# A change to a kernel

A Trainium2 kernel in Tile. Each change is traced through the code before it is run; then its result is given, and at the end why.

## The inputs

From the reference program:

~~~python
D_MODEL = 1024
BATCH = 1
SEQ = 1024
DEPTH = 1
CHUNK = 64
HEAD_DIM = 64
N_HEADS_A = 8
N_HEADS_B = 8
WIDTH_A = N_HEADS_A * HEAD_DIM
WIDTH_B = N_HEADS_B * HEAD_DIM
LEFT_CHUNKS = 8
BAND = (LEFT_CHUNKS + 1) * CHUNK
REL_CLIP = 256
N_REL = 2 * REL_CLIP + 1
SB_BLOCK = 128
D_FF = -(-8 * D_MODEL // (3 * 256)) * 256
IN_COLS = 3 * WIDTH_A + 3 * WIDTH_B + 2 * D_MODEL
DEEPNORM_ALPHA = (2 * DEPTH) ** 0.25
DEEPNORM_BETA = (8 * DEPTH) ** -0.25
LN_EPS = 1e-5
kernel_name = "hybrid_chunk_relbias_stickbreaking_deepnorm"
_drawn_inputs = setup_inputs
def setup_inputs(seed: int = 0) -> dict:
    key = jax.random.key(seed)
    ks = jax.random.split(key, 16)
    D = D_MODEL
    x = jax.random.normal(ks[0], (BATCH, SEQ, D), jnp.float32)
    w_in = jax.random.normal(ks[1], (DEPTH, D, IN_COLS), jnp.float32) * D ** -0.5
    col_scale = jnp.concatenate([
        jnp.ones((2 * WIDTH_A,)), jnp.full((WIDTH_A,), DEEPNORM_BETA),
        jnp.ones((2 * WIDTH_B,)), jnp.full((WIDTH_B,), DEEPNORM_BETA),
        jnp.ones((2 * D,))]).astype(jnp.float32)
    w_in = w_in * col_scale
    b_gate = 0.01 * jax.random.normal(ks[2], (DEPTH, 2 * D), jnp.float32)
    rel_bias = 0.1 * jax.random.normal(ks[3], (DEPTH, N_HEADS_A, N_REL), jnp.float32)
    w_proj_a = jax.random.normal(ks[4], (DEPTH, WIDTH_A, D), jnp.float32) * WIDTH_A ** -0.5
    w_proj_b = jax.random.normal(ks[5], (DEPTH, WIDTH_B, D), jnp.float32) * WIDTH_B ** -0.5
    w_out = jax.random.normal(ks[6], (DEPTH, D, D), jnp.float32) * (D ** -0.5 * DEEPNORM_BETA)
    ln1_g = 1.0 + 0.02 * jax.random.normal(ks[7], (DEPTH, D), jnp.float32)
    ln1_b = 0.02 * jax.random.normal(ks[8], (DEPTH, D), jnp.float32)
    w_ffn_in = jax.random.normal(ks[9], (DEPTH, D, 2 * D_FF), jnp.float32) * D ** -0.5
    w_ffn_out = jax.random.normal(ks[10], (DEPTH, D_FF, D), jnp.float32) * (D_FF ** -0.5 * DEEPNORM_BETA)
    ln2_g = 1.0 + 0.02 * jax.random.normal(ks[11], (DEPTH, D), jnp.float32)
    ln2_b = 0.02 * jax.random.normal(ks[12], (DEPTH, D), jnp.float32)
    return {"x": x, "w_in": w_in, "b_gate": b_gate, "rel_bias": rel_bias,
            "w_proj_a": w_proj_a, "w_proj_b": w_proj_b, "w_out": w_out,
            "ln1_g": ln1_g, "ln1_b": ln1_b, "w_ffn_in": w_ffn_in,
            "w_ffn_out": w_ffn_out, "ln2_g": ln2_g, "ln2_b": ln2_b}
def setup_inputs(seed=0):
    import zlib
    import numpy as np
    out = dict(_drawn_inputs(seed))
    spreads = {}
    factors = {'b_gate': 64.0,
     'rel_bias': 8.0,
     'w_proj_a': 3.309,
     'ln1_g': 2.749,
     'ln1_b': 2.86,
     'ln2_g': 7.991,
     'ln2_b': 8.159}
    for name, (base, spread) in spreads.items():
        noise = np.random.default_rng([zlib.crc32(name.encode()), seed]).standard_normal(out[name].shape)
        drawn = base * np.exp(spread * noise) if base else spread * noise
        out[name] = __import__('jax').numpy.asarray(drawn.astype(out[name].dtype))
    for name, factor in factors.items():
        out[name] = (out[name] * factor).astype(out[name].dtype)
    return out
~~~

## The kernel

This version passes the check below. Parts that the changes do not touch are left out, as marked.

~~~python
from contextlib import ExitStack
import numpy as np
import concourse.bacc as _bacc
import concourse.bass as bass
import concourse.tile as tile
from concourse import bass_utils, mybir
from concourse.masks import make_identity
from concourse._compat import with_exitstack
F32 = mybir.dt.float32
F32R = mybir.dt.float32r
AF = mybir.ActivationFunctionType
ALU = mybir.AluOpType
PSUM = bass.MemoryType.PSUM
DRAM = bass.MemoryType.DRAM
P = 128
S = 1024
D = 1024
KT = D // P
DH = 64
N_PAIR = 4
N_REL = 513
D_FF = 2816
NF = D_FF // P
ALPHA = 2.0 ** 0.25
EPS = 1e-5
BIG = 1e30
HW = 512
LO, HI = slice(0, HW), slice(HW, 2 * HW)
LAG = 2
LEAD = ((6, 8, 9, 9, 10, 10, 11, 11, 12, 12, 13, 13), (7, 8, 9, 9, 10, 10, 11, 11, 12, 12, 13, 14))
FILL = (18, 18, 18, 18, 18, 18, 18, 34, 38, 38, 38, 38, 39, 37, 38, 38)
AHEAD = 8
SLOTS = dict(bw=9, pt=4, yt=3, qs=2, kh=2, kl=2, v=2, gt=3, kp=4, op=8, xt=16)
BANKS = dict(mm=2, sc=2, tr=3, pv=1)
@with_exitstack
def hybrid_trunk_kernel(ctx: ExitStack, tc, x, xt, w_first, w_v, w_in, b_gate, rel_bias, w_proj,
                        w_out, ln1_g, ln1_b, ln1_gb, w_ffn_in, w_ffn_out, ln2_g, ln2_b, out):
    nc = tc.nc
    cst = ctx.enter_context(tc.tile_pool(name="cst", bufs=1))
    sml = ctx.enter_context(tc.tile_pool(name="sml", bufs=4))
    ps = ctx.enter_context(tc.tile_pool(name="ps", bufs=1, space=PSUM))
    dr = ctx.enter_context(tc.tile_pool(name="dr", bufs=1, space=DRAM))
    pool = ctx.enter_context(tc.tile_pool(name="slots", bufs=1))
    def slot(tag, name, dtype=F32):
        return pool.tile([P, 1024], dtype, tag=tag, name=name, bufs=SLOTS[tag])
    turn_of = {}
    def cycle(tags, name, dtype=F32):
        turn_of[tags] = turn_of.get(tags, -1) + 1
        return slot(tags[turn_of[tags] % len(tags)], name, dtype)
    QKV = ("qs", "kh", "kl", "v")
    def bank(tag, name):
        return ps.tile([P, HW], F32, tag=tag, name=name, bufs=BANKS[tag])
    def dram(name, n):
        return [dr.tile([P, 1024], F32, name=f"{name}{i}") for i in range(n)]
    mm = nc.tensor.matmul
    tr = nc.tensor.transpose
    dma = nc.sync.dma_start
    ident = cst.tile([P, P], F32, name="ident")
    make_identity(nc, ident)
    neghalf = cst.tile([P, 1], F32, name="neghalf")
    nc.gpsimd.memset(neghalf, -0.5)
    bg = cst.tile([P, 16], F32, name="bg")
    q_dr = [dr.tile([2 * P, S], F32, name=f"q_dr{i}") for i in range(8)]
    k_dr = [dr.tile([2 * P, S], F32, name=f"k_dr{i}") for i in range(8)]
    v_dr = [dr.tile([P, 8192], F32, name=f"v_dr{i}") for i in range(2)]
    y_dr = dram("y_dr", 8)
    g_dr = dram("g_dr", 16)
    m_dr = dram("m_dr", 8)
    n1_dr = dram("n1_dr", 8)
    GROUPS = ((0, 5), (5, 11))
    ORDER = (1, 2, 5, 3, 6, 7, 4)
    s_dr = [{p: dr.tile([P, (q1 - q0) * 1024], F32, name=f"s_dr{g}_{p}") for p in ORDER}
            for g, (q0, q1) in enumerate(GROUPS)]
    rel_dr = dr.tile([8, 896], F32, name="rel_dr")
    def split(dst_h, dst_l, src):
        return (nc.scalar.copy(dst_h, src),
                nc.vector.tensor_tensor(dst_l, src, dst_h.bitcast(F32), ALU.subtract))
    def mm3(acc, pairs):
        n = len(pairs)
        i = 0
        for lh, ll, rh, rl in pairs:
            mm(acc, lh, rh, start=(i == 0), stop=False)
            mm(acc, lh, rl, start=False, stop=False)
            i += 1
            mm(acc, ll, rh, start=False, stop=(i == n))
    def prep_left(W, nm, src, tag="op", raw="gt"):
        L = W["L"] = slot(raw, f"wL{nm}")
        dma(L, src)
        W["hl"] = split_w(L, f"wl{nm}", tag)
    def split_w(raw, nm, tag):
        h = slot(tag, f"{nm}h", F32R)
        l = slot(tag, f"{nm}l", F32R)
        split(h, l, raw)
        return h, l
    def prep_right(W, nm, src, tag, tag_a=None, swap=False):
        W["R"] = slot("gt", f"wR{nm}")
        dma(W["R"], src)
        right_sums_b(W, nm, tag)
        right_sums_a(W, nm, tag_a or tag, swap)
    def right_sums_b(W, nm, tag):
        sub = ALU.subtract
        L, R = W["L"], W["R"]
        ta = slot("kp", f"ta{nm}")
        tb = slot("kp", f"tb{nm}")
        nc.vector.tensor_tensor(ta[:, LO], R[:, LO], L[:, LO], sub)
        nc.vector.tensor_tensor(tb[:, LO], R[:, HI], ta[:, LO], sub)
        nc.vector.tensor_tensor(tb[:, HI], L[:, HI], tb[:, LO], sub)
        W["hb"] = split_w(tb, f"wb{nm}", tag)
        W["ta"] = ta
    def right_sums_a(W, nm, tag, swap=False):
        R, ta = W["R"], W["ta"]
        a, b = (LO, HI) if swap else (HI, LO)
        nc.vector.tensor_tensor(ta[:, HI], R[:, a], R[:, b], ALU.subtract)
        W["ha"] = split_w(ta, f"wa{nm}", tag)
    def prep_last(W, nm, tag):
        c = slot(tag, f"wc{nm}", F32R)
        split(c[:, LO], c[:, HI], W["R"][:, HI])
        W["c"] = c
    def product(acc, W, ops, p, first):
# ... lines 120 to 127 left out
        for kt in range(4):
            ks = slice(kt * P, (kt + 1) * P)
            rh, rl = ops[p][kt]
            for i, (lw, rx) in enumerate(((wh, rh), (wh, rl), (wl, rh))):
                mm(acc, lw[:, ks], rx, start=(first and kt == i == 0),
                   stop=(kt == 3 and i == 2), skip_group_check=not first)
    added = []
    def pair_steps(nm, W, ops, c, done, xtag="mm"):
        st = {}
        def begin(key, tag, p):
            st[key] = bank(tag, f"{key}{nm}")
            product(st[key], W, ops, p, True)
        def add(dst, src):
            added[:] = [nc.vector.tensor_tensor(dst, src, dst, ALU.add)]
        def p1():
            begin("sx", xtag, 1)
            nc.scalar.copy(c("11"), st["sx"])
        def p2():
            begin("sy", "sc", 2)
            add(c("11"), st["sy"])
            done("11", None)
        def p6():
            product(st["sx"], W, ops, 6, False)
            nc.scalar.copy(c("12"), st["sx"])
        def p5():
            begin("sz", "sc", 5)
            nc.scalar.copy(c("22"), st["sz"])
        def p7():
            product(st["sx"], W, ops, 7, False)
            add(c("22"), st["sx"])
            done("22", None)
        def p3():
            product(st["sz"], W, ops, 3, False)
            add(c("12"), st["sz"])
            done("12", None)
        def p4():
            product(st["sx"], W, ops, 4, False)
            done("21", st["sx"])
        return [p1, p2, p6, p5, p7, p3, p4]
    work = []
    for br in range(2):
        for i in range(4):
            work.append(("qk", br * 4 + i, br * 12 + i, br * 12 + 4 + i))
    V_AT = 5
    work.insert(V_AT, ("v",))
    N_GATE, N_SQUASHED = 5, 4
    work += [("g", j, 24 + j, 32 + j) for j in range(N_GATE)]
    Wa = [dict() for _ in work]
    def left(i):
        prep_left(Wa[i], f"p{i}", w_in[work[i][2]])
    def right(i):
        prep_right(Wa[i], f"p{i}", w_in[work[i][3]], "op")
        prep_last(Wa[i], f"p{i}", "kp")
# ... lines 181 to 183 left out
        for nm in ("s24", "s13"):
# ... lines 185 to 189 left out
    def x_part(k, cs):
        return xraw[k][:, cs]
    warm = cst.tile([P, 256], F32, name="warm")
    nc.vector.memset(warm, 0.0)
    warm_ps = bank("mm", "warm")
    for _ in range(4):
        mm(warm_ps[:, 0:256], warm[:, 0:P], warm, start=True, stop=True)
    xh, xl = [], []
    for k in range(KT):
# ... lines 199 to 202 left out
    def x_in(ks, cs):
        for k in ks:
            dma(xraw[k][:, cs], xt[int(cs == HI), k])
    def split_x(k, cs):
        return split(xh[k][:, cs], xl[k][:, cs], x_part(k, cs))
    def in_order(instructions):
        for ins in instructions:
            tc.keep_in_program_order(ins)
# ... lines 211 to 222 left out
    def s_sums(kt):
        a_lo, a_hi, b_lo, b_hi = (x_part(k, cs) for k in (kt, kt + 4) for cs in (LO, HI))
        s24 = slot("kp", f"s24_{kt}")
        put = nc.vector.tensor_tensor
        put(b_hi, a_hi, b_hi, ALU.add)
        put(s24[:, LO], b_hi, a_lo, ALU.subtract)
        put(s24[:, HI], b_lo, s24[:, LO], ALU.subtract)
        put(b_lo, a_lo, a_hi, ALU.subtract)
        split(*sops["s24", kt], s24)
    def s13_split(kt, cs, src):
        split(*(t[:, cs] for t in sops["s13", kt]), x_part(kt + 4, src))
    def s_op(nm, half):
        return [tuple(t[:, half] for t in sops[nm, kt]) for kt in range(4)]
# ... lines 236 to 239 left out
    def small_inputs():
        rel_sb = cycle(QKV, "rel_sb")[0:8, 0:896]
        rel_in = cycle(QKV, "rel_in")[0:8, 0:N_REL]
        nc.gpsimd.dma_start(rel_in, rel_bias)
        nc.gpsimd.tensor_copy(rel_sb[:, 383:896], rel_in[:, ::-1])
        nc.gpsimd.tensor_copy(rel_sb[:, 0:383], rel_in[:, 512:513].to_broadcast([8, 383]))
        nc.gpsimd.dma_start(rel_dr, rel_sb)
        dma(bg, b_gate)
    def store_hl(d, hi, lo):
        parts = d.rearrange("(p n) c -> n p c", n=2)
        for n, t in enumerate((hi.bitcast(F32), lo)):
            dma(parts[n], t)
    def project_plain(i):
        pair = work[i][1]
        accs = {(side, half.start): bank("pv" if side and half == HI else "tr",
                                         f"plain{side}_{half.start}")
                for half in (LO, HI) for side in range(2)}
        def part(side, half, k, first, last):
            o = (k // 2 % 2) * HW + side * 2 * P + (k % 2) * P
            wh, wl = (t[:, o:o + P] for t in w0hl[k // 4])
            for n, (lw, rx) in enumerate(((wh, xh), (wh, xl), (wl, xh))):
                mm(accs[side, half.start], lw, rx[k][:, half], start=(first and n == 0),
                   stop=(last and n == 2))
        for k in range(KT):
# ... lines 264 to 268 left out
        def take():
            for side, (scale, d) in enumerate(((-0.125, q_dr), (1.0, k_dr))):
                h = cycle(("qs", "kl"), f"hi{side}_{i}", F32R)
                t = cycle(("qs", "kl"), f"lo{side}_{i}")
                for half in (LO, HI):
                    acc = accs[side, half.start]
                    nc.scalar.activation(h[:, half], acc, AF.Copy, scale=scale)
                    nc.vector.scalar_tensor_tensor(t[:, half], acc, scale,
                                                   h[:, half].bitcast(F32),
                                                   ALU.mult, ALU.subtract)
                store_hl(d[pair], h, t)
        return take
    def project(i):
        kind, pair = work[i][:2]
        tl = {}
        def tile_of(side):
            if side not in tl:
                tl[side] = cycle(("qs", "kl") if i < 3 and side == "1" else QKV, f"c{side}_{i}")
            return tl[side]
        def c(name):
            return tile_of(name[1])[:, (LO, HI)[int(name[0]) - 1]]
        def out_qk(side):
            scale = (-0.125 if pair < 4 else 0.125) if side == "1" else 1.0
            t = tl[side]
            h = cycle(QKV, f"hi{side}_{i}", F32R)
            nc.scalar.activation(h, t, AF.Copy, scale=scale)
            nc.vector.scalar_tensor_tensor(t, t, scale, h.bitcast(F32), ALU.mult, ALU.subtract)
            d = (q_dr, k_dr)[side == "2"]
            store_hl(d[pair], h, t)
        def out_g(side):
            col = (int(side) - 1) * 8 + pair
            if pair < N_SQUASHED:
                nc.scalar.activation(tl[side], tl[side], AF.Sigmoid, bias=bg[:, col:col + 1])
            dma(g_dr[2 * pair + int(side) - 1], tl[side])
        out = dict(qk=out_qk, g=out_g)[kind]
        def done(name, acc):
            if name == "21":
                nc.scalar.copy(c("21"), acc)
                out("1")
            elif name == "12":
                out("2")
        return pair_steps(f"p{i}", Wa[i], ops_x, c, done, "pv" if i == 3 else "mm")
    v_src = [[None] * 2 for _ in range(3)]
    v_ops = {}
    def v_load():
        for n, (blk, tags) in enumerate(((0, ("gt", "gt")), (3, ("gt", "kp")), (2, ("kp", "kp")))):
            for h, tag in enumerate(tags):
                v_src[n][h] = slot(tag, f"wv{blk}_{h}")
        again = [slot("kp", "wv1_60"), cycle(QKV, "wv1_61")]
        for n, blk in ((0, 0), (2, 2), (1, 3)):
            for h in range(2):
                dma(v_src[n][h], w_v[blk, h])
        for h in range(2):
            dma(again[h], w_v[1, h])
        v_src.append(again)
    def v_prepare(p):
        put, sub = nc.vector.tensor_tensor, ALU.subtract
        v_ops[p] = []
        for h in range(2):
            X, U, Z, Y = (v_src[n][h] for n in range(4))
            hi, lo = (slot("op", f"v{s}{p}_{h}", F32R) for s in "hl")
            src = {1: X, 2: Z, 5: X, 3: U, 4: Z}.get(p)
            if src is None:
                src = Y if p == 6 else slot("gt", f"wv1_{p}{h}")
# ... lines 333 to 341 left out
    def v_steps():
        bx, by, tiles = [None] * 4, [None] * 4, {}
        def spread(ap):
            return ap.rearrange("p (n c) -> p n c", n=8)
        def tile_of(name, j):
            if (name, j) not in tiles:
                tiles[name, j] = cycle(QKV, f"vc{name}_{j}")
            o = spread(tiles[name, j])
            return o[:, :, 0:DH].bitcast(F32R), o[:, :, DH:P]
        def done(name, j, src):
            hi, lo = tile_of(name, j)
            split(hi, lo, src)
            br, t = int(name in ("12", "22")), j + 4 * int(name[0] == "2")
            dma(v_dr[br][:, t * 1024:(t + 1) * 1024], tiles[name, j])
        def step(p, following):
            accs = by if p in (2, 5, 3) else bx
            first = p in (1, 2, 5)
            def run():
                if following:
                    v_prepare(following)
                if first:
                    for j in range(4):
                        tag = ("mm", "mm", "sc", "sc")[j] if accs is by else ("tr", "tr", "tr", "pv")[j]
                        accs[j] = bank(tag, f"v{p}_{j}")
                for h in range(2):
                    for j in range(4):
                        for i in range(2):
# ... lines 369 to 371 left out
                            for n, (a, b) in enumerate(((xh_, wh), (xh_, wl), (xl_, wh))):
                                mm(accs[j], a, b, start=(first and kt == n == 0),
                                   stop=(kt == 3 and n == 2), skip_group_check=True)
                for j in range(4):
# ... lines 376 to 389 left out
    def aside_work(i):
        if i == 3:
            small_inputs()
        if i in (3, 6):
            sum_wo(i // 6)
        if i >= len(work) - 9:
            store_proj(i - len(work) + 9)
    def run_pairs(steps, left, right, also=lambda i: None, first=2, aside=lambda i: None,
                        then=lambda: None, wide=None, then_right=None, early=lambda: None):
        n = len(steps)
        for j in range(first):
            for p in steps[j][:2]:
# ... lines 402 to 404 left out
        for i in range(n):
            rest = steps[i][2:] if i < first else steps[i]
            for j, p in enumerate(rest):
# ... lines 408 to 419 left out
                if j == 1 and i + 2 < n and wide not in (i + 1, i + 2):
                    left(i + 2)
                aside(i)
            also(i)
    def begin_w(srcs, name, raw, hl, lo_eng, in_turn=False):
# ... lines 425 to 433 left out
            def part(cs):
                for ins in (nc.scalar.copy(hi[:, cs], r[:, cs]),
                            lo_eng.tensor_tensor(lo[:, cs], r[:, cs], hi[:, cs].bitcast(F32),
                                                 ALU.subtract)):
                    if tied:
                        tc.keep_in_program_order(ins)
# ... lines 440 to 446 left out
    def load_w(*args):
        return begin_w(*args)()
    wt_dr = {n: dram(f"wt_dr{n}_", 2) for n in ("t1", "t2", "t3", "t4")}
    wo_src = {n: [w_out[b, j] for j in range(2)] for b, n in enumerate(("11", "12", "21", "22"))}
    def sum_wo(j):
        put, sub = nc.vector.tensor_tensor, ALU.subtract
        x_, y_, z_, u_ = (cycle(QKV, f"wo{n}r{j}") for n in ("11", "12", "21", "22"))
        for t, n in ((x_, "11"), (y_, "12"), (u_, "22"), (z_, "21")):
            dma(t, wo_src[n][j])
        put(x_, y_, x_, sub)
        put(y_, y_, u_, sub)
        put(u_, u_, x_, sub)
        put(z_, z_, u_, sub)
        for t, n in ((x_, "t1"), (y_, "t3"), (u_, "t2"), (z_, "t4")):
            dma(wt_dr[n][j], t)
    wp_dr = [dram(f"wp_dr{i}_", 2) for i in range(8)]
    def store_proj(i):
        br, cc = divmod(i, 4)
        take = lambda name, dtype=F32: cycle(QKV, name, dtype)
        srcs = [(cs, w_proj[2 * cc + j][:, br * HW:(br + 1) * HW])
                for j, cs in enumerate((LO, HI))]
        for d, t in zip(wp_dr[i], load_w(srcs, f"proj{i}", take, take, nc.vector)):
            dma(d, t.bitcast(F32))
    def of(tag):
        return lambda name, dtype=F32: slot(tag, name, dtype)
    def begin_gate(i, lo_eng):
        return begin_w(w_in[24 + (i % 2) * 8 + i // 2], f"g{i}", of("op"), of("op"), lo_eng)
    def gate(i, w, half_way, freed=None):
        gt = slot("gt", f"gate{i}")
        acc = [bank("mm", f"gps{i}_{hf}") for hf in range(1 if freed is None else 2)]
        def part(hf, k):
            ks = slice(k * P, (k + 1) * P)
            for j, (lw, rx) in enumerate(((w[0], xh), (w[0], xl), (w[1], xh))):
                mm(acc[hf], lw[:, ks], rx[k][:, (LO, HI)[hf]], start=(k == j == 0),
                   stop=(k == KT - 1 and j == 2))
                yield 1.0
        def take(hf):
            nc.scalar.copy(gt[:, (LO, HI)[hf]], acc[hf])
        if freed is None:
            for hf in range(2):
                if hf:
                    acc.append(bank("mm", f"gps{i}_1"))
                    half_way()
                for k in range(KT):
# ... lines 491 to 508 left out
    def left_again(i):
        Wa[i]["L"] = slot("gt", f"wLp{i}")
        dma(Wa[i]["L"], w_in[work[i][2]])
# ... lines 512 to 518 left out
    s_sums(2)
    prep_left(Wa[3], "p3", w_in[work[3][2]], raw="kp")
    right_sums_b(Wa[1], "p1", "op")
    s_sums(3)
    def rest_of_start():
        right_sums_a(Wa[1], "p1", "op")
        for kt in range(4):
            s13_split(kt, LO, HI)
        for kt in range(4):
            s13_split(kt, HI, LO)
        prep_last(Wa[1], "p1", "kp")
    def right_or_v(i):
        if i + 1 == V_AT:
            v_load()
            v_prepare(1)
        else:
            right(i + 1)
    run_pairs([v_steps() if i == V_AT else project(i) for i in range(1, len(work))],
              lambda i: left(i + 1) if i > 2 else left_again(3) if i == 2 else None,
              right_or_v, first=3, then=rest_of_start, also=aside_work, wide=V_AT - 1, then_right=2)
    first_gate = 2 * N_GATE
    first_w = begin_gate(first_gate, nc.vector)()
    def load_qk(hd):
        i, h = hd["i"], hd["h"]
        n = 2 * i + h
        rows = slice(h * P, (h + 1) * P)
        for key in ("qs", "kh", "kl"):
            t = hd[key] = slot(key, f"{key}{n}", F32R)
            if key == "qs":
                dma(t.bitcast(F32), q_dr[i][rows])
            else:
                src = k_dr[i][rows].rearrange("(p n) c -> p n c", n=2)
                j = ("kh", "kl").index(key)
                dma(t.bitcast(F32), src[:, j:j + 1].broadcast_to([DH, 2, S]))
        if hd["br"] == 0:
            hd["end_bias"] = rel_bias_tile(hd)
    def load_v(hd):
        n = 2 * hd["i"] + hd["h"]
        t = slot("v", f"v{n}", F32R)
        hd["v"] = t.rearrange("p (t c) -> p t c", t=8)
        src = v_dr[n // 8].rearrange("p (t n c) -> p n t c", t=8, n=8)
        dma(hd["v"].bitcast(F32), src[:, n % 8])
    def scores(name, hd, b, c0, n):
        q = hd["qs"][:, b * P:(b + 1) * P]
        ksl = slice(b * P + c0, b * P + c0 + n)
        sc = bank("sc", name)
        mm(sc[:, 0:n], q, hd["kh"][:, ksl], start=True, stop=False)
        if n == P:
            fill_until(state["t"] + 0.5)
        mm(sc[:, 0:n], q, hd["kl"][:, ksl], start=False, stop=True)
        return sc
    def weight_tiles(nm, g):
        if g == 0:
            return [slot("bw", f"w_{nm}_{i}") for i in range(4)]
        t = [slot("bw", f"w_{nm}_{i}") for i in range(2)]
        return [t[0][:, 0:512], t[0][:, 512:896], t[1][:, 0:256], t[1][:, 256:384]]
    def rel_bias_tile(hd):
        head = hd["n"]
        braw = slot("kp", f"braw{head}")
        src = rel_dr[head:head + 1, 0:640]
        dma(braw[:, 0:640],
            bass.AP(tensor=src.tensor, offset=src.offset, ap=[[1, P], [1, 640]]))
        def end(tied=True):
            bias = hd["bias"] = slot("kp", f"bias{head}")
            ins = nc.scalar.activation(bias[:, 0:640], braw[:, 0:640][:, ::-1], AF.Copy, scale=-1.0)
            if tied:
                tc.keep_in_program_order(ins)
            eng = nc.vector if tied else nc.gpsimd
            eng.memset(bias[0:DH, 576:640], BIG)
            eng.memset(bias[DH:P, 0:DH], BIG)
        return end
    undivided = []
    def flush_soft():
        while undivided:
            undivided.pop()()
    def soft_block(hd, b, s):
        nm = f"a{hd['n']}_{b}"
        bias = hd["bias"]
        w = min(5, 8 - b) * P
        st = sml.tile([P, 4], F32, name=f"st_{nm}", tag="st", bufs=8)
        cuts = [(0, 320), (320, 320)] if w == 640 else [(0, w)]
        for i, (c0, n) in enumerate(cuts):
            sc = scores(f"sc_{nm}_{i}", hd, b, c0, n)
            nc.vector.tensor_tensor_reduce(
                out=s[:, c0:c0 + n], in0=sc[:, 0:n], in1=bias[:, c0:c0 + n],
                op0=ALU.add, op1=ALU.min, scale=1.0,
                scalar=(3.0e38 if i == 0 else st[:, 0:1]), accum_out=st[:, i:i + 1])
        flush_soft()
        m = len(cuts) - 1
        nc.scalar.activation(s[:, 0:w], s[:, 0:w], AF.Exp, bias=st[:, m:m + 1],
                             scale=-1.0, accum_out=st[:, 2:3])
        def divide():
            nc.vector.reciprocal(st[:, 3:4], st[:, 2:3])
            nc.gpsimd.tensor_scalar(s[:, 0:w], s[:, 0:w], st[:, 3:4], 0.0, ALU.mult, ALU.add)
        undivided.append(divide)
    aside = []
    def ident_ps():
        if not aside:
            aside.append(bank("tr", "ident_ps"))
            nc.vector.memset(aside[0], 0.0)
            nc.vector.tensor_copy(aside[0][:, 0:P], ident)
        return aside[0]
    def stick_block(hd, b, be):
        nm = f"b{hd['n']}_{b}"
        flush_soft()
        w = (8 - b) * P
        kp = slot("kp", f"kp_{nm}")
        nc.gpsimd.memset(be[:, 0:1], 0.0)
        c1 = max((4 - b) * P, 320)
        cuts = [(0, c1), (c1, w - c1)] if b < 4 else [(0, w)]
        for c0, n in cuts:
            sc = scores(f"sc_{nm}_{c0}", hd, b, c0, n)
            e = c0 + n
            m0 = max(c0, 1)
            nc.scalar.activation(kp[:, c0:e], sc[:, 0:n], AF.Sigmoid, scale=-1.0)
            nc.scalar.activation(be[:, m0:e], sc[:, m0 - c0:n], AF.Sigmoid)
            if c0 == 0:
                nc.vector.tensor_tensor_scan(kp[:, 0:e], kp[:, 0:e], ident_ps()[:, 0:e], 0.0,
                                             ALU.mult, ALU.add)
            else:
                nc.vector.tensor_tensor_scan(kp[:, c0:e], kp[:, c0:e], ident_ps()[:, 0:n],
                                             kp[:, c0 - 1:c0], ALU.mult, ALU.bypass)
            nc.gpsimd.tensor_tensor(be[:, m0:e], be[:, m0:e], kp[:, m0 - 1:e - 1], ALU.mult)
    later = []
    def value_steps(hd, g, wt):
        br, h = hd["br"], hd["h"]
        reach = (4, 8)[br]
        q0 = 4 * g
        nm = f"{'ab'[br]}{hd['n']}_{g}"
        pv = []
        kbs = [4, 5, 6, 7, 3, 2, 1, 0] if g == 0 else [7, 6, 5, 4]
        steps = []
        for i, kb in enumerate(kbs):
            lo_q = max(q0, kb - reach)
            hi_q = min(q0 + 3, kb)
            n = (hi_q - lo_q + 1) * P
            pts = []
            def turn(tied=False, kb=kb, lo_q=lo_q, hi_q=hi_q, n=n, pts=pts):
                tp = bank("tr", f"tp_{nm}_{kb}")
                for qb in range(lo_q, hi_q + 1):
                    ins = tr(tp[:, (qb - lo_q) * P:(qb - lo_q + 1) * P],
                             wt[qb - q0][:, (kb - qb) * P:(kb - qb + 1) * P], ident)
                    if tied and qb == lo_q:
                        tc.keep_in_program_order(ins)
                pt = slot("pt", f"pt_{nm}_{kb}", F32R)
                split(pt[:, 0:n], pt[:, HW:HW + n], tp[:, 0:n])
                pts.append(pt)
            def mult(i=i, kb=kb, lo_q=lo_q, n=n, pts=pts):
                v = hd["v"]
                if i == 0:
                    pv.append(bank("pv", f"pv_{nm}"))
                last = i == len(kbs) - 1
                cs = slice((lo_q - q0) * P, (lo_q - q0) * P + n)
                pt = pts[0]
                mm(pv[0][:, cs], v[:, kb, :], pt[:, 0:n], start=(i == 0), stop=False)
                if n == P:
                    fill_until(state["t"] + 0.5)
                mm(pv[0][:, cs], v[:, kb, :], pt[:, HW:HW + n], start=False, stop=last)
                if last:
                    yt = hd["yt"]()
                    r = slice(h * DH, (h + 1) * DH)
                    gs = slice(g * HW, (g + 1) * HW)
                    if hd["i"] == 7:
                        nc.scalar.copy(yt[r, gs], pv[0][DH:P])
                        nc.vector.tensor_tensor(yt[r, gs], pv[0][0:DH], yt[r, gs], ALU.add)
                        if h == 1:
                            if g == 0:
                                yh[7], yl[7] = (slot("xt", f"y{p}7", F32R) for p in "hl")
                            last_y[:] = split(yh[7][:, gs], yl[7][:, gs], yt[:, gs])
                    else:
                        if g == 0:
                            hd["yv"] = slot("yt", f"yv_{nm}")
                        yv = hd["yv"]
                        both, other = (yt, yv) if h == 0 else (yv, yt)
                        nc.scalar.copy(both[:, gs], pv[0])
                        dma(other[r, gs], both[(DH, 0)[h]:(P, DH)[h], gs])
                        def add():
                            nc.gpsimd.tensor_tensor(yt[r, gs], yt[r, gs], yv[r, gs], ALU.add)
                            if h == 1 and g == 1:
                                if hd["i"] > 4:
                                    for n, cs in ((6, LO), (8, HI)):
                                        later.append([n, lambda cs=cs: split_y(hd["i"], yt, cs)])
                                else:
                                    dma(y_dr[hd["i"]], yt)
                        later.append([3 + hd["br"], add])
            steps.append((turn, mult))
        return steps
    rest = []
    def fill_all():
# ... lines 708 to 716 left out
        def freed(k):
            if k < 4:
                ends[k] = begin_y(k)
            if 1 < k < 6:
                ends[k - 2](LO)
                pieces.append(lambda: ends[k - 2](HI))
            elif k > 5:
                pieces.pop(0)()
# ... lines 725 to 727 left out
        for cc in range(4):
            if cc < 3:
                end = begin_proj(0, cc + 1)
            for j in range(2):
# ... lines 732 to 736 left out
                for hf, cs in enumerate((LO, HI)):
                    acc = bank("mm", f"yAps{c}_{hf}")
                    if j == 1 and hf == 0 and cc < 3:
                        got.append(end())
                    for k in range(4):
                        ks = slice(j * HW + k * P, j * HW + (k + 1) * P)
                        for n, (lw, rx) in enumerate(((w[0], yh), (w[0], yl), (w[1], yh))):
                            mm(acc, lw[:, ks], rx[k][:, cs], start=(k == n == 0),
                               stop=(k == 3 and n == 2))
                            yield 1.0
# ... lines 747 to 757 left out
            if cc < 3:
                w = got.pop()
    def begin_proj(br, cc):
        hl = [slot("op", f"wy{p}{br}_{cc}", F32R) for p in "hl"]
        for d, t in zip(wp_dr[4 * br + cc], hl):
            dma(t.bitcast(F32), d)
        return lambda: hl
    def begin_gA(c):
        t = slot("gt", f"gA{c}")
        dma(t, g_dr[2 * c])
        return t
    KEEP, kept = 5, {}
    yh, yl, last_y = [None] * 8, [None] * 8, []
    def begin_y(i):
        raw = slot("op", f"yraw{i}")
        dma(raw, y_dr[i])
        return lambda cs: split_y(i, raw, cs)
    def split_y(i, raw, cs):
        if yh[i] is None:
            yh[i] = slot("xt", f"yh{i}", F32R)
            yl[i] = slot("xt", f"yl{i}", F32R)
        hi, lo = yh[i][:, cs], yl[i][:, cs]
        tc.keep_in_program_order(nc.scalar.copy(hi, raw[:, cs]))
        tc.keep_in_program_order(
            nc.gpsimd.tensor_tensor(lo, raw[:, cs], hi.bitcast(F32), ALU.subtract))
    def squash(t, c, br, tie=tc.keep_in_program_order):
        col = br * 8 + c
        if c >= N_SQUASHED:
            tie(nc.scalar.activation(t, t, AF.Sigmoid, bias=bg[:, col:col + 1]))
    fill = fill_all()
    state = dict(t=0.0, done=False)
    def fill_until(t):
        while state["t"] < t and not state["done"]:
            try:
                state["t"] += next(fill)
            except StopIteration:
                state["done"] = True
    heads = []
    for i in range(8):
        ytile = []
        def yt_of(i=i, ytile=ytile):
            if not ytile:
                ytile.append(slot("yt", f"yt{i}"))
            return ytile[0]
        for h in range(2):
            heads.append(dict(br=i // 4, h=h, n=(i % 4) * 2 + h, yt=yt_of, i=i))
    wunits, vsteps = [], []
    for hd in heads:
        for g in range(2):
            box = []
            for j in range(4):
                def unit(hd=hd, g=g, j=j, box=box):
                    if j == 0:
                        box.extend(weight_tiles(f"{'ab'[hd['br']]}{hd['n']}_{g}", g))
                    (soft_block, stick_block)[hd["br"]](hd, 4 * g + j, box[j])
                wunits.append(unit)
            for st in range(8 - 4 * g):
# ... lines 815 to 820 left out
    for hd in heads[:2]:
# ... lines 822 to 824 left out
    for si, (hd, g, st, box) in enumerate(vsteps):
# ... lines 826 to 830 left out
        if pos == 4:
            if hidx < 15:
                load_v(heads[hidx + 1])
            else:
                next_w = begin_proj(1, 3)()
        early = hd["br"] == 0 and st == LAG - 1 and len(pend) == LAG
        if early and g == 1:
            pend.pop(0)()
        if hidx == 7 and pos in (3, 4):
            if pos == 4:
                fill_until(goal + 2)
            goal += pos - 1 + 3 * (pos // 4)
        elif hd["br"] == 0 and pos in (3, 5):
            goal += 4 - pos
        if hd["br"] == 0 and pos == 2:
            fill_until(goal + 0.5)
        tied = False
        while wi < min(hidx * 8 + LEAD[hd["br"]][pos], len(wunits)):
            wunits[wi]()
            wi += 1
            tied = hd["br"] == 1
        if hidx == 7 and pos == 4:
            tied = True
# ... lines 854 to 870 left out
        goal += FILL[hidx] / nhead
        fill_until(goal if hd["br"] == 1 and st == LAG else 0.5 * (last + goal))
        if early and g == 0:
            pend.pop(0)()
        pend.append(mult)
        wait = hd["br"] == 0 and st == LAG
        while len(pend) > LAG + wait:
            pend.pop(0)()
        fill_until(goal)
# ... lines 880 to 885 left out
    OUT = (1, 2, 5, 3, 6, 7, 4)
    KT_ORDER = (2, 3, 1, 0)
    put, sub = nc.vector.tensor_tensor, ALU.subtract
    lanes = dict(s=last_y[:1], v=last_y[1:])
    def tied(lane, ins):
        for before in lanes.get(lane, ()):
            tc.add_manual_dep(ins.ins, before.ins.name, mybir.DependencyInfo(
                mybir.DependencyClass.NoSync, mybir.DependencyReason.DATA), reason="lane")
        lanes[lane] = [ins]
        return ins
    def chain(ins):
        return tied("v", ins)
    def chain_s(ins):
        return tied("s", ins)
    def halve(dst_h, dst_l, src):
        hi, lo = split(dst_h, dst_l, src)
        chain_s(hi)
        chain(lo)
    def plus(dst, src):
        tied("p", nc.gpsimd.dma_start(dst, src, accum_op=ALU.add))
    def x_rows(tt, cs):
        return x[tt * P:(tt + 1) * P, cs]
    def more_acc(tag):
        tt = len(acc_t)
        acc_t.append(slot(tag, f"acc{tt}"))
        if tt > 3:
            dma(acc_t[tt][:, LO], x_rows(tt, LO))
    wo_raw = {}
    def load_wo(p, tag="xt"):
        src = {1: wo_src["11"], 2: wo_src["21"], 3: wo_src["22"], 5: wt_dr["t1"], 6: wt_dr["t2"],
               7: wt_dr["t3"], 4: wt_dr["t4"]}[p]
        wo_raw[p], wo[p] = {}, {}
        for j in (1, 0):
            t = slot(tag, f"wor{p}_{j}")
            wo["last"] = dma(t, src[j])
            wo_raw[p][j] = t
    def wo_split(p, j):
        h, l = (slot("xt", f"wo{n}{p}_{j}", F32R) for n in "hl")
        halve(h, l, wo_raw[p][j])
        wo[p][j] = (h, l)
    def m_split(p, kt):
        src = {1: (4, LO), 2: (0, LO), 4: (0, HI), 5: (4, HI), 3: (0, LO), 6: (0, HI), 7: (4, LO)}[p]
        o = {5: lambda *a: slot("bw", *a), 4: lambda *a: slot("pt", *a)}.get(
            p, lambda *a: cycle(QKV, *a))(f"m{p}_{kt}", F32R)
        halve(o[:, LO], o[:, HI], m_raw[kt + src[0]][:, src[1]])
        m_ops[p][kt] = o
    def sum_3(kt):
        a = m_raw[kt + 4]
        chain(put(a[:, LO], a[:, HI], a[:, LO], sub))
    def sum_1(kt):
        a, b = m_raw[kt + 4], m_raw[kt]
        chain(put(a[:, HI], a[:, HI], b[:, HI], ALU.add))
    def sum_2(kt):
        a, b = m_raw[kt + 4], m_raw[kt]
        chain(put(b[:, HI], b[:, HI], a[:, LO], ALU.add))
    def sum_4(kt):
        b = m_raw[kt]
        chain(put(b[:, LO], b[:, LO], b[:, HI], sub))
        m_split(3, kt)
    def part(f, *args):
        return lambda: f(*args)
    aside = {
        1: [part(m_split, 1, 2)],
        2: [part(m_split, 1, 3)],
# ... lines 950 to 955 left out
    for n, c in enumerate((6, 7, 5, 4, 2, 3, 1, 0)):
# ... lines 957 to 972 left out
        else:
            mA = slot("op", f"mA{c}")
            dma(mA, m_dr[c])
        todo = list(aside.get(n, ()))
        for hf, cs in enumerate((LO, HI)):
            acc = bank(("sc", "mm")[hf], f"yBps{c}_{hf}")
            mm3(acc, [(w[0][:, ks], w[1][:, ks], yh[4 + k][:, cs], yl[4 + k][:, cs])
                      for k, ks in ((k, slice((c % 2) * HW + k * P, (c % 2) * HW + (k + 1) * P))
                                    for k in range(4))])
            for _ in range((len(todo) + 1) // 2 if hf == 0 else len(todo)):
                todo.pop(0)()
            chain(put(gB[:, cs], acc, gB[:, cs], ALU.mult))
# ... lines 985 to 989 left out
    def bcast(src, t):
        dma(t, bass.AP(tensor=src.tensor, offset=src.offset, ap=[[0, P], [1, D]]))
        return t
    marks = {}
    def mark(name, n, t, tie=lambda ins: ins):
        if name not in marks:
            marks[name] = sml.tile([P, 24], F32, name=f"bn{name}", tag="bn")
        st = marks[name]
        tie(nc.vector.bn_stats(st[:, 6 * n:6 * n + 6], t))
        if n == 0:
            tie(nc.vector.tensor_scalar(st[:, 2:3], st[:, 2:3], EPS * D / ALPHA ** 2, None,
                                        ALU.add))
    def statistics(name, n, tie=lambda ins: ins):
        mv = sml.tile([P, 4], F32, name=f"mv{name}", tag="mv")
        tie(nc.vector.bn_aggr(mv[:, 0:2], marks[name][:, 0:6 * n]))
        nc.gpsimd.tensor_tensor(mv[:, 2:3], mv[:, 1:2], neghalf, ALU.pow)
        return mv
    gb_1 = cst.tile([P, 16], F32, name="gb_1")
# ... lines 1008 to 1010 left out
    def scaled(dst, src, k):
        chain_s(nc.scalar.activation(dst, src, AF.Identity, bias=gb_1[:, 8 + k:9 + k],
                                     scale=gb_1[:, k:k + 1]))
    def x1_operands(hf, acc_t, kts=range(4)):
        for kt in kts:
            tps = []
            for k in (kt, kt + 4):
                tp = bank("tr", f"x1ps{hf}_{k}")
                for j in range(4):
                    ins = tr(tp[:, j * P:(j + 1) * P],
                             acc_t[4 * hf + j][:, k * P:(k + 1) * P], ident)
                    if j == k == 0:
                        tc.keep_in_program_order(ins)
                tps.append(tp)
            if hf == 0:
                raw = slot("op", f"x1raw{kt}")
# ... lines 1027 to 1042 left out
    def split_two(src, pa, pb, tags, kt):
        h = cycle(tags, f"x1S{pa}{pb}h_{kt}", F32R)
        l = cycle(tags, f"x1S{pa}{pb}l_{kt}", F32R)
        split(h, l, src)
        ops_1[pa].append((h[:, LO], l[:, LO]))
        ops_1[pb].append((h[:, HI], l[:, HI]))
    def x1_sums(kt):
        raw, low = x1raw[kt], x1low[kt]
        put(raw[:, LO], low[:, LO], raw[:, LO], sub)
        put(low[:, LO], low[:, LO], low[:, HI], ALU.add)
        put(low[:, HI], low[:, HI], raw[:, LO], ALU.add)
        split_two(low, 5, 6, ("xt",), kt)
    def x1_more_sums(kt):
        raw, low = x1raw[kt], x1low[kt]
        put(raw[:, HI], raw[:, HI], low[:, HI], sub)
        split_two(raw, 7, 3, QKV, kt)
# ... lines 1059 to 1062 left out
    x_, z_, y_, u_ = (t[:, cs] for t in f_raw[2:] for cs in (LO, HI))
    Wf = [dict() for _ in range(NF)]
    def left_f(f):
        prep_left(Wf[f], f"f{f}", w_ffn_in[f], "op")
    def right_f(f):
        prep_right(Wf[f], f"f{f}", w_ffn_in[NF + f], "bw", swap=True)
        if f > 1:
            prep_last(Wf[f], f"f{f}", "op")
    def plain_half(half, x1, between=lambda: None):
        accs = []
        for key, tag in (("hl", "mm"), ("hr", "sc")):
            accs.append(bank(tag, f"plain{key}_{half.start}f"))
            wh, wl = Wf[0][key]
            mm3(accs[-1], [(wh[:, k * P:(k + 1) * P], wl[:, k * P:(k + 1) * P], *x1[k])
                           for k in (0, 4, 1, 5, 2, 6, 3, 7)])
            if key == "hl":
                between()
        gt0, h0 = first_h
        nc.scalar.activation(gt0[:, half], accs[0], AF.Silu)
        nc.vector.tensor_tensor(h0[:, half], accs[1], gt0[:, half], ALU.mult)
    more_x1 = [lambda kt=kt: x1_sums(kt) for kt in range(4)]
    def next_x1():
        more_x1.pop(0)()
    def plain_rest():
        plain_half(HI, ops_21 + ops_1[4], lambda: [x1_more_sums(kt) for kt in range(4)])
        h_tiles[0] = first_h[1]
    def up_steps(f):
        tl = {}
        def c(name):
            if name == "12":
                if "h" not in tl:
                    tl["h"] = cycle(("yt", "yt", "yt", "bw"), f"h{f}")
                return tl["h"][:, LO]
            if "t" not in tl:
                tl["t"] = slot(("yt", "yt", "bw")[f] if f < 3 else "kp", f"gt{f}")
            return tl["t"][:, LO if name == "11" else HI]
        def done(name, acc):
            if name == "11":
                nc.scalar.activation(c("11"), c("11"), AF.Silu)
            elif name == "12":
                nc.vector.tensor_tensor(c("12"), c("12"), c("11"), ALU.mult)
            elif name == "21":
                h = tl["h"]
                nc.scalar.activation(h[:, HI], acc, AF.Silu)
                nc.vector.tensor_tensor(h[:, HI], h[:, HI], c("22"), ALU.mult)
                h_tiles[f] = h
                if f % 2:
                    pieces.extend(left_sums(f // 2))
        return pair_steps(f"f{f}", Wf[f], ops_1, c, done, "pv" if f == 2 else "mm")
    h_tiles, pieces = {}, []
    SL, last_q = ("op", "op", "op", "kp"), NF // 2 - 1
    def rows_of(v, cs):
        return bass.AP(tensor=v.tensor, offset=v.offset + cs.start,
                       ap=[[0, P], [1, cs.stop - cs.start]])
# ... lines 1117 to 1120 left out
        def out(p, src):
            def piece():
                name = f"sl{q}_{p}"
                o = cycle(SL, name, F32R) if q < 8 else slot("op" if q < last_q else "pt", name, F32R)
                split(o[:, LO], o[:, HI], src)
                dma(s_dr[g][p][:, i * 1024:(i + 1) * 1024], o.bitcast(F32))
            return piece
        def put(dst, in0, in1, op):
            return lambda: nc.vector.tensor_tensor(dst, in0, in1, op)
# ... lines 1130 to 1134 left out
    def next_piece(i):
        if pieces:
            pieces.pop(0)()
    taken = []
    def norm_1(tt):
        mv, t = statistics(f"1_{tt}", 2, chain), acc_t[tt]
        tied("p", nc.gpsimd.tensor_scalar(mv[:, 3:4], mv[:, 0:1], mv[:, 2:3], -1.0,
                                          ALU.mult, ALU.mult))
        return lambda: chain_s(nc.scalar.activation(t, t, AF.Identity, bias=mv[:, 3:4],
                                                    scale=mv[:, 2:3]))
    bx, by = [None] * 4, [None] * 4
    def project_out(p, j):
        accs = by if p in (2, 5, 3) else bx
        first = p in (1, 2, 5)
        if first:
            accs[j] = bank(("tr", "tr", "tr", "pv")[j] if accs is by
                           else ("mm", "mm", "sc", "sc")[j], f"ops{p}_{j}")
        for i, kt in enumerate(KT_ORDER):
            lh, ll = (m_ops[p][kt][:, c + j * P:c + (j + 1) * P] for c in (0, HW))
            wh, wl = (w[:, (LO, HI)[kt % 2]] for w in wo[p][kt // 2])
            for n, (a, b) in enumerate(((lh, wh), (lh, wl), (ll, wh))):
                mm(accs[j], a, b, start=(first and i == n == 0), stop=(i == 3 and n == 2),
                   skip_group_check=not first)
        tt, cs = j + 4 * (p in (5, 7, 4)), (LO, HI)[p in (5, 7, 3, 6)]
# ... lines 1159 to 1168 left out
    def split_f0(n):
        key, t, tag = (("hl", L0, "op"), ("hr", R0, "bw"))[n]
        h, l = Wf[0][key] = [slot(tag, f"wf0{key}{i}", F32R) for i in "hl"]
        halve(h, l, t)
    def split_f1(p):
        src, terms, tag = {1: (x_, (), "op"), 5: (x_, (y_, x_), "bw"), 6: (x_, (u_, x_), "bw"),
                           2: (z_, (), "op"), 4: (z_, (z_, x_), "bw"), 7: (y_, (y_, u_), "bw"),
                           3: (u_, (), "bw")}[p]
        if terms:
            chain(put(src, *terms, sub))
        o = Wf[1].setdefault("all", {})[p] = slot(tag, f"wf1_{p}", F32R)
        halve(o[:, LO], o[:, HI], src)
    def rest_of_acc():
        for _ in range(3):
            more_acc("yt")
        more_acc("bw")
    aside = {
        (1, 0): [part(load_wo, 5), part(load_wo, 3), part(m_split, 2, 0), part(m_split, 4, 0),
                 part(sum_3, 0), part(sum_1, 0)],
# ... lines 1188 to 1233 left out
    def second_half():
        x1_operands(1, acc_t, (0,))
        split_f1(7)
        split_f1(3)
        x1_operands(1, acc_t, (1, 2, 3))
        for tt in range(4, 8):
            dma(n1_dr[tt], acc_t[tt])
        Wf[2]["hl"] = split_w(Wf[2]["L"], "wlf2", "bw")
        first_h.extend(slot("yt", n) for n in ("gt0", "h0"))
# ... lines 1243 to 1249 left out
    RIGHT = (QKV * 2 + ("bw",) * 2, ("bw",) * 9 + QKV * 2)
    steps = [(g, p) for g in range(len(GROUPS)) for p in ORDER]
    END = len(steps) - 1
# ... lines 1253 to 1256 left out
    def load_rows(tts):
        if "g" not in rows_1:
            rows_1["g"] = slot("bw", "ln1g")
            nc.gpsimd.dma_start(rows_1["g"], rows_of(ln1_g, slice(0, D)))
        for tt in tts:
            rows_1[tt] = slot("bw", f"n{tt}")
            nc.gpsimd.dma_start(rows_1[tt], n1_dr[tt])
    def residual(tt, cs):
        t, g, acc, put = rows_1[tt][:, cs], rows_1["g"][:, cs], acc_t[tt][:, cs], nc.vector.tensor_tensor
        if (tt, cs.start) in based:
            put(t, t, g, ALU.mult)
            put(acc, acc, t, ALU.add)
        else:
            based.add((tt, cs.start))
            put(acc, t, g, ALU.mult)
            put(acc, acc, b1[:, cs], ALU.add)
    RESIDUAL = {2: (0,), 3: (1, 2), 4: (3, 4), 5: (5, 6), 6: (7,)}
    def load_right(g, side):
        q0 = GROUPS[g][0]
        raw[g, side] = [slot(tag, f"wd{side}_{q0 + i}") for i, tag in enumerate(raw_tags[g][side])]
        for i, t in enumerate(raw[g, side]):
            dma(t, w_ffn_out[q0 + i, side])
    def load_left(s):
        g, p = steps[s]
        lefts[s] = [slot("xt", f"sl{g}_{p}_{i}", F32R) for i in range(GROUPS[g][1] - GROUPS[g][0])]
        for i, t in enumerate(lefts[s]):
            dma(t.bitcast(F32), s_dr[g][p][:, i * 1024:(i + 1) * 1024])
    def right_piece(s, i):
        g, p = steps[s]
        sub, put = ALU.subtract, nc.vector.tensor_tensor
        L, R = raw[g, 0][i], raw[g, 1][i] if p not in (1, 2) else None
# ... lines 1288 to 1300 left out
    def prepare(s):
        g = steps[s][0]
        return [lambda i=i: right_piece(s, i) for i in range(GROUPS[g][1] - GROUPS[g][0])]
    def emit(todo, n):
        for _ in range(min(n, len(todo))):
            todo.pop(0)()
    def take_down(t, acc, cs, dst, base=None):
        nc.vector.scalar_tensor_tensor(t[:, dst], acc[:, cs], 1 / ALPHA,
                                       (t if base is None else base)[:, dst], ALU.mult, ALU.add)
    bx, by = [None] * 4, [None] * 4
# ... lines 1311 to 1337 left out
    def mark_2(tt, n, c0, c1):
        mark(f"2_{tt}", n, acc_t[tt][:, c0:c1])
    def norm_2_split(tt, n):
        (g, b), t, mv = norm2, acc_t[tt], statistics(f"2_{tt}", n)
        rows = out[tt * P:(tt + 1) * P]
        nc.vector.scalar_tensor_tensor(t, t, mv[:, 0:1], g, ALU.subtract, ALU.mult)
        nc.scalar.activation(t[:, HI], t[:, HI], AF.Copy, scale=mv[:, 2:3])
        nc.gpsimd.dma_start(rows[:, HI], t[:, HI], accum_op=ALU.add)
        def rest():
            nc.vector.scalar_tensor_tensor(t[:, LO], t[:, LO], mv[:, 2:3], b[:, LO],
                                           ALU.mult, ALU.add)
            dma(rows[:, LO], t[:, LO])
        return rest
    def norm_2(tt, n, lone):
        (g, b), t, mv = norm2, acc_t[tt], statistics(f"2_{tt}", n)
        for cs in (LO, HI) if tt == 7 else (slice(0, D),):
            nc.vector.scalar_tensor_tensor(t[:, cs], t[:, cs], mv[:, 0:1], g[:, cs],
                                           ALU.subtract, ALU.mult)
            if lone:
                nc.vector.scalar_tensor_tensor(t[:, cs], t[:, cs], mv[:, 2:3], b[:, cs],
                                               ALU.mult, ALU.add)
            else:
                nc.scalar.activation(t[:, cs], t[:, cs], AF.Copy, scale=mv[:, 2:3])
                nc.gpsimd.tensor_tensor(t[:, cs], t[:, cs], b[:, cs], ALU.add)
            dma(out[tt * P:(tt + 1) * P, cs], t[:, cs])
# ... lines 1363 to 1420 left out
def granules(w):
    k, n = w.shape[0] // P, w.shape[1] // P
    return np.ascontiguousarray(w.reshape(k, P, n, P).transpose(2, 1, 0, 3).reshape(n, P, k * P))
# ... lines 1424 to 1444 left out
def kernel(**inputs):
    arrs = layout(inputs)
    nc = _bacc.Bacc("TRN2", target_bir_lowering=False, num_devices=1,
                     dynamic_dma_scratch_size=1024)
    ap = {n: nc.dram_tensor(f"in_{n}_dram", a.shape, mybir.dt.from_np(a.dtype),
                            kind="ExternalInput").ap() for n, a in arrs.items()}
    o = nc.dram_tensor("out_0_dram", (1, S, D), F32, kind="ExternalOutput").ap()
    with tile.TileContext(nc) as tc:
        hybrid_trunk_kernel(tc, **ap, out=o[0])
    r = bass_utils.run_bass_kernel_spmd(
        nc, [{f"in_{n}_dram": a for n, a in arrs.items()}], core_ids=[0])
    return np.ascontiguousarray(r.results[0]["out_0_dram"][:, ::-1, :])
~~~

## The check

Each version is built for the chip and then run in the instruction-level simulator with its race detector on. The run must end, and the outputs must be finite and agree with the reference within bounds. A version can fail by a data race, a semaphore race, a deadlock, NaN or inf, wrong values, a read of memory that it has not written, or a refusal by the build. The simulator fills memory that was never written with NaN and refuses most reads of bytes that still belong to an earlier tile. Tile gives a tile its slot at its first write; tiles of one tag take their slots in the order in which the code first writes them, while other ready work may be reordered; a deadlock over slots is found when the kernel is built. The race detector takes semaphore waits and drains, with what follows from them, as order. Queue order serves between TensorE's matmuls and transposes, except in the row-tile case below; on another engine it does not order a compute instruction's write after an earlier compute instruction's read, whatever the distance. It also counts as data races, when nothing orders them, two engines on one PSUM bank and 32-partition quadrant, reads included; two matmuls from different row tiles of one tiling mode into one bank and quadrant; and two Pool instructions in which different Q7 cores both read or both write the same 16 partitions, the cores being counted from each operand's start partition. A wait on an engine's compute instruction covers its earlier compute instructions. Most reads of SBUF or PSUM bytes last written under another tensor's name are refused, padding included.

## Change 1, to the kernel above

~~~diff
--- before.py
+++ after.py
@@ -31,7 +31,7 @@
 FILL = (18, 18, 18, 18, 18, 18, 18, 34, 38, 38, 38, 38, 39, 37, 38, 38)
 AHEAD = 8
 SLOTS = dict(bw=9, pt=4, yt=3, qs=2, kh=2, kl=2, v=2, gt=3, kp=4, op=8, xt=16)
-BANKS = dict(mm=2, sc=2, tr=3, pv=1)
+BANKS = dict(mm=2, pv=1, t0=1, t1=1, t2=1, s0=1, s1=1)
 @with_exitstack
 def hybrid_trunk_kernel(ctx: ExitStack, tc, x, xt, w_first, w_v, w_in, b_gate, rel_bias, w_proj,
                         w_out, ln1_g, ln1_b, ln1_gb, w_ffn_in, w_ffn_out, ln2_g, ln2_b, out):
@@ -48,7 +48,11 @@
         turn_of[tags] = turn_of.get(tags, -1) + 1
         return slot(tags[turn_of[tags] % len(tags)], name, dtype)
     QKV = ("qs", "kh", "kl", "v")
+    RINGS = dict(tr=("t0", "t1", "t2"), b=("t0", "t1"), id=("t2",), sc=("s0", "s1"), a=("t0", "s0", "t1", "s1", "t2"))
     def bank(tag, name):
+        if tag in RINGS:
+            turn_of[tag] = turn_of.get(tag, -1) + 1
+            tag = RINGS[tag][turn_of[tag] % len(RINGS[tag])]
         return ps.tile([P, HW], F32, tag=tag, name=name, bufs=BANKS[tag])
     def dram(name, n):
         return [dr.tile([P, 1024], F32, name=f"{name}{i}") for i in range(n)]
@@ -561,7 +565,7 @@
     def scores(name, hd, b, c0, n):
         q = hd["qs"][:, b * P:(b + 1) * P]
         ksl = slice(b * P + c0, b * P + c0 + n)
-        sc = bank("sc", name)
+        sc = bank("sc" if hd["br"] else "a", name)
         mm(sc[:, 0:n], q, hd["kh"][:, ksl], start=True, stop=False)
         if n == P:
             fill_until(state["t"] + 0.5)
@@ -614,7 +618,7 @@
     aside = []
     def ident_ps():
         if not aside:
-            aside.append(bank("tr", "ident_ps"))
+            aside.append(bank("id", "ident_ps"))
             nc.vector.memset(aside[0], 0.0)
             nc.vector.tensor_copy(aside[0][:, 0:P], ident)
         return aside[0]
@@ -654,7 +658,7 @@
             n = (hi_q - lo_q + 1) * P
             pts = []
             def turn(tied=False, kb=kb, lo_q=lo_q, hi_q=hi_q, n=n, pts=pts):
-                tp = bank("tr", f"tp_{nm}_{kb}")
+                tp = bank("ab"[hd["br"]], f"tp_{nm}_{kb}")
                 for qb in range(lo_q, hi_q + 1):
                     ins = tr(tp[:, (qb - lo_q) * P:(qb - lo_q + 1) * P],
                              wt[qb - q0][:, (kb - qb) * P:(kb - qb + 1) * P], ident)
~~~

### Trace

1. The hunks in order.
 - `BANKS`: tags `sc` (2) and `tr` (3) give way to `t0`,`t1`,`t2`,`s0`,`s1`, one buffer each; `mm` and `pv` stay.
 - `RINGS` and `bank`: a ring name takes its next tag from a counter in `turn_of`.
 - `scores`: branch-0 heads draw from ring `a` (t0,s0,t1,s1,t2), branch-1 heads from `sc` (s0,s1).
 - `ident_ps`: ring `id`, which is t2 only.
 - `turn`: `"ab"[hd["br"]]`, ring `a` for branch 0 and ring `b` (t0,t1) for branch 1.

2. Space. Before: 2+2+3+1 = 8 banks. After: 2+1+1+1+1+1+1 = 8. A `[P, 512]` fp32 tile is 2 KiB, one bank, and the Trainium skill's PSUM page gives 8 banks per partition. It fits.

3. Can the counters collide with those of `cycle`? `cycle` is called with tuples, such as `QKV`, and `bank` with strings, "tr" or "a". The dictionary keys differ. Every name passed to `bank` in printed code (mm, pv, tr, sc, a, b, id) is in `RINGS` or `BANKS`; the ring result always is in `BANKS`. No KeyError shows.

4. Operands: shape, dtype and memory of each tile are unchanged, so matmul, transpose and scan operands stay legal. Each bank tile is still written by its own `mm`, `tr` or `memset` before its reads.

5. Ordinary phases. With three `tr` tiles in rotation over t0,t1,t2, the fourth waits for the first. `v_steps` draws three "tr" and two "sc" banks at once: three consecutive turns give three distinct tags, and two give s0 and s1. The same holds for `project_out`. `project_plain` draws three "tr" tiles plus `pv`, also distinct. These close.

6. Branch 0 in steady state: `soft_block` opens one bank per cut, the vector reduce drains it; `turn` opens one, `split` drains it. Both are short-lived and read by engines that need nothing later, so a shared ring of five seems to flow.

7. The long-lived tile is `ident_ps`. It is created once, `if not aside`, and read by each `tensor_tensor_scan` in every `stick_block`, for heads 8 to 15. Its t2 buffer is released only after the last scan of head 15. In branch 1, turns use t0,t1 and scores s0,s1, so none asks for t2. Does anything from branch 0 ask for t2 after `ident_ps` has been created?

8. Run the unit loop at `hidx == 7`: `while wi < min(hidx * 8 + LEAD[hd["br"]][pos], len(wunits))`. Head 7 has `i=3`, branch 0, and `LEAD[0]` = (6, 8, 9, 9, 10, ...). At pos 1 the bound is 56+8 = 64, so units 0..63 are out, the last soft blocks. At pos 2 it is 56+9 = 65: unit 64 runs, the first `stick_block` of head 8, whose first cut has `c0 == 0` and calls `ident_ps()`. From here t2 belongs to it.

9. Head 7 has 8 + 4 = 12 value steps. The code that calls `turn` lies in left-out lines 854 to 870, but `tied` is set after the unit loop and is an argument of `turn`, and `pend.append(mult)` follows in the same iteration. So turns at pos 2 to 11, ten of them, follow `ident_ps`. Even a shift of a position or two leaves eight or more.

10. Each calls `bank("a", ...)`. All soft blocks are out, and branch-1 scores draw from "sc", so these turns are the sole draws on ring `a`. Ten consecutive draws from a ring of five contain t2 exactly twice, whatever the counter's phase; even five would contain it once. Take the first, at one of pos 2 to 6. Its tile is written after `ident_ps` under tag t2 with `bufs=1`, so its first transpose waits for the last scan of head 15.

11. Could the scheduler reach that scan by reordering? The blocked turn feeds its `pt`, whose `mult` writes the `pv` bank of head 7. `pv` has one buffer, so every later head's accumulation waits. `pt` has four slots, first written in code order, so later splits queue behind the blocked one and later turns keep t0 and t1 occupied. Those turns read the `bw` weight tiles, which then stay held: nine slots, against six per head (4 for g=0, 2 for g=1) over eight heads. So stick blocks of head 15 never get a weight tile, and the last scan never runs. The cycle closes.

12. Did the old version have this? Tag `tr` had three buffers; `ident_ps` held one and turns circulated in the other two. That freedom is lost by fixed tags.

13. Remaining place: `fill_all` and its "mm" banks are unchanged. The bodies of `run_pairs`, `x1_operands` and `fill_all` are partly left out and are not needed here. Bank races: different tags are different banks, and same-tag reuse waits on release.

14. Weighing: one fault, on every schedule, met when slots are assigned at build: head 7's turns ask for t2 while `ident_ps` holds it until head 15. The forecast is a deadlock over slots.

Verdict before the run: it deadlocks (chance of passing: 4 in 100).

### Result

The version deadlocked.

~~~text
DeadlockException: Deadlock detected!
Tile w_b0_0_3_4412 (needed by I-4555, InstMemset from kernel.py::630) is waiting for a slot of tag 'bw' of pool 'slots' (bufs=9); all of that tag's slots are held by w_a7_0_0_4173, w_a7_0_1_4174, w_a7_0_2_4175, w_a7_0_3_4176, w_a7_1_0_4327, w_a7_1_1_4328, w_b0_0_0_4409, w_b0_0_1_4410, w_b0_0_2_4411.
Tile tp_a7_0_3_4488 (needed by I-4489, InstMatmult from kernel.py::663) is waiting for a slot of tag 't2' of pool 'ps' (bufs=1); all of that tag's slots are held by ident_ps_4422.
Tile v9_4742 (needed by I-4743, InstDMACopy from kernel.py::564) is waiting for a slot of tag 'v' of pool 'slots' (bufs=2); all of that tag's slots are held by v7_4214, v8_4463.
Tile qs10_4831 (needed by I-4832, InstDMACopy from kernel.py::552) is waiting for a slot of tag 'qs' of pool 'slots' (bufs=2); all of that tag's slots are held by qs8_4281, qs9_4548.
Tile kh10_4833 (needed by I-4834, InstDMACopy from kernel.py::556) is waiting for a slot of tag 'kh' of pool 'slots' (bufs=2); all of that tag's slots are held by kh8_4283, kh9_4550.
Tile kl10_4835 (needed by I-4836, InstDMACopy from kernel.py::556) is waiting for a slot of tag 'kl' of pool 'slots' (bufs=2); all of that tag's slots are held by kl8_4285, kl9_4552.
Tile sc_b0_3_0_4556 (needed by I-4557, InstMatmult from kernel.py::569) is waiting for a slot of tag 's0' of pool 'ps' (bufs=1); all of that tag's slots are held by tp_a7_0_1_4528.
Tile tp_a7_1_7_4570 (needed by I-4571, InstMatmult from kernel.py::663) is waiting for a slot of tag 's1' of pool 'ps' (bufs=1); all of that tag's slots are held by sc_b0_3_320_4563.
Tile tp_a7_1_5_4615 (needed by I-4616, InstMatmult from kernel.py::663) is waiting for a slot of tag 't0' of pool 'ps' (bufs=1); all of that tag's slots are held by tp_a7_0_2_4501.
If the tiles on a line above must be live at the same time, raise bufs= for their tag or give some of them another tag.
  line 1456, in kernel: with tile.TileContext(nc) as tc:
~~~

## Trying a fix

Steps 8 to 10 found this fault: tp_a7_0_3 is the head 7 turn that asks for t2, whose one buffer ident_ps_4422 holds. The w_b0_0_3, s0, s1 and t0 lines follow from it. Head 7's turns must leave ring "a" once `aside` is filled.

~~~diff
--- before.py
+++ after.py
@@ -659,5 +659,5 @@
             pts = []
             def turn(tied=False, kb=kb, lo_q=lo_q, hi_q=hi_q, n=n, pts=pts):
-                tp = bank("ab"[hd["br"]], f"tp_{nm}_{kb}")
+                tp = bank("b" if hd["br"] or aside else "a", f"tp_{nm}_{kb}")
                 for qb in range(lo_q, hi_q + 1):
                     ins = tr(tp[:, (qb - lo_q) * P:(qb - lo_q + 1) * P],
~~~

After `ident_ps` exists, every turn draws t0 or t1 and every stick score s0 or s1, so t2 stays with the scans. Branch 0 keeps its ring of five until then, and the total stays 8 banks. Turns in flight fall to two, as when `tr` had three buffers and one was held. What remains is a later phase with left-out lines, where "tr" or "sc" turns might meet a long-lived bank; that risk looks small. Chance of passing: 86 in 100.

The patched version passed the check.

The run confirms that head 7's turns can give up `t2` once `ident_ps` exists, and that the left-out later phases fit the single-buffer tags; the patched version was not run on a chip. The patch cures the fault for the check. It gives up only the ring of five for head 7's turns after `ident_ps`. The forecast's doubt over later phases rested on left-out lines.

## Why change 1 failed

The rule comes from the message and the check: a slot passes on only after its holder is released, and tiles of one tag are first written in code order. Before the change, a turn could take whichever `tr` buffer came free, so one buffer held for all of branch 1 left two in use. A tag fixed at the draw takes that choice away.

On a chip. The build stops while the instructions are being ordered, so no program exists and nothing reaches a chip.

The trace in hindsight. The forecast was right, by the right cause; steps 8 to 10 decided it.

The message fits step 10's count: from `t2` for `tp_a7_0_3`, the ring gives `t0`, `s0`, `t1`, then `s1` for `tp_a7_1_7`, `t2` again, and `t0` for `tp_a7_1_5`. So `t2` is asked for twice.

Step 6 leaves something out in "read by engines that need nothing later": `split` needs one of four `pt` slots, and these are first written in code order, so a `split` also queues behind an earlier blocked one. Step 11 corrects this without saying so.

Beside what step 11 names, the message shows `s0` held by a head 7 turn, blocking a score of head 8. Weight tiles already run out at `w_b0_0_3`, in head 8, long before head 15.

Step 9 leaned on left-out lines for where `turn` is called. The failing run shows that head 7's turns do come after `ident_ps`, and the patched version passes once those turns leave ring `a`.

To carry over. When a rotating pool is split into single-buffer tags and one tag is given to a tile with a long life, check every draw that can land on that tag after that tile's first write, and whether the tile's last read waits for that draw. Look above all at the trailing steps of the previous phase that run ahead of or beside the new one.
